# A change to a kernel

A Trainium2 kernel in raw Bass. Each change is traced through the code before it is run; then its result is given, and at the end why.

## The inputs

From the reference program:

~~~python
D_MODEL = 1024
BATCH = 1
SEQ = 256
DEPTH = 2
PLE_DIM = 256
D_FF = 2816
LN_EPS = 1e-5
DEEPNORM_ALPHA = (2 * DEPTH) ** 0.25
DEEPNORM_BETA = (8 * DEPTH) ** -0.25
MACARON_W = 0.5
RW_HEADS = 8
RW_HEAD = 64
RW_WIDTH = RW_HEADS * RW_HEAD
RW_DECAY_LORA = 64
RW_AAA_LORA = 64
RW_GATE_LORA = 160
RW_GN_EPS = 1e-5 * RW_HEAD
GLA_HEADS = 4
GLA_DK = 64
GLA_DV = 128
GLA_GATE_LORA = 16
GLA_GATE_NORM = 16.0
GLA_CHUNK = 64
GDN_HEADS = 4
GDN_DK = 128
GDN_DV = 128
GDN_CONV = 4
GDN_CHUNK = 64
HEAD_NORM_EPS = 1e-6
L2_EPS = 1e-6
N_BRANCH = 3
BRANCH_WIDTH = 512
RW_SPLITS = (RW_WIDTH, RW_WIDTH, RW_WIDTH, RW_DECAY_LORA, RW_AAA_LORA, RW_GATE_LORA)
GLA_SPLITS = (GLA_HEADS * GLA_DK, GLA_HEADS * GLA_DK, GLA_HEADS * GLA_DV, GLA_GATE_LORA, GLA_HEADS * GLA_DV)
GDN_QKV = GDN_HEADS * (2 * GDN_DK + GDN_DV)
GDN_SPLITS = (GDN_QKV, GDN_HEADS, GDN_HEADS, GDN_HEADS * GDN_DV)
RW_IN = sum(RW_SPLITS)
D_IN = sum(GROUP_SPLITS)
GRID_W = 64
CTX_LEN = 256
N_MIXERS = 2
def setup_inputs(seed=0):
    out = dict(first_inputs(seed))
    for name, value in second_inputs(seed + 1).items():
        if name != "x":
            out[name + "_2"] = value
    return out
def setup_inputs(seed=0):
    import zlib
    import numpy as np
    out = dict(_drawn_inputs(seed))
    spreads = {}
    factors = {'rw_w2': 8.0,
     'rw_a0': 8.0,
     'rw_a2': 3.638,
     'rw_k_k': 8.0,
     'rw_k_a': 8.0,
     'rw_r_k': 3.361,
     'rw_gn_g': 8.0,
     'rw_gn_b': 8.0,
     'gla_gk_w2': 8.0,
     'gla_norm_g': 8.0,
     'gdn_a_log': 3.57,
     'gdn_norm_g': 8.0,
     'ctx_2': 2.802,
     'norm_mix_w_2': 3.761,
     'attn_q_norm_2': 8.0,
     'attn_k_norm_2': 8.0,
     'hgrn_out_norm_2': 6.819,
     'norm_ffn_w_2': 3.311}
    for name, (base, spread) in spreads.items():
        noise = np.random.default_rng([zlib.crc32(name.encode()), seed]).standard_normal(out[name].shape)
        drawn = base * np.exp(spread * noise) if base else spread * noise
        out[name] = jnp.asarray(drawn.astype(out[name].dtype))
    for name, factor in factors.items():
        out[name] = (out[name] * factor).astype(out[name].dtype)
    return out
~~~

## The kernel

This version passes the check below. Parts that the changes do not touch are left out, as marked.

~~~python
from contextlib import ExitStack
import numpy as np
import concourse.bass as bass
from concourse import mybir
F32 = mybir.dt.float32
U32 = mybir.dt.uint32
ACT = mybir.ActivationFunctionType
ALU = mybir.AluOpType
AX = mybir.AxisListType
P = 128
D = 1024
KT = D // P
SEQ = 256
# ... lines 14 to 21 left out
RING = 3
# ... lines 23 to 31 left out
        self.wait_ge, self.sem_inc = eng.wait_ge, eng.sem_inc
    def up(self, sem, n=1):
        self.raised[sem.name] = self.raised.get(sem.name, 0) + n
        return n
    def sent(self, sem):
        return self.raised[sem.name]
    def due(self, sem, n=1):
        self.seen[sem.name] = self.seen.get(sem.name, 0) + n
        return self.seen[sem.name]
class Banks:
    def __init__(self, banks, filled, freed):
        self.banks, self.filled, self.freed = banks, filled, freed
        self.opened = self.taken = 0
    def next_free(self):
        return self.opened + 1
    def free_bank(self):
        self.opened += 1
        return self.banks[(self.opened - 1) % len(self.banks)]
    def next_filled(self):
        return self.taken + 1
    def filled_bank(self):
        self.taken += 1
        return self.banks[(self.taken - 1) % len(self.banks)]
def constants():
# ... lines 56 to 74 left out
    for name, m in parts.items():
        at[name] = (n, m.shape[1])
        cols.append(m.astype(np.float32))
# ... lines 78 to 82 left out
def two_blocks(nc, a, out):
    ctx = ExitStack()
    with ctx:
        def sb(name, shape, dt=F32):
            return ctx.enter_context(nc.sbuf_tensor(name, shape, dt))
        def sem(name):
            return ctx.enter_context(nc.semaphore(name))
        L_ready = sem("L_ready")
        PT_ready = sem("PT_ready")
# ... lines 92 to 94 left out
        act_step = sem("act_step")
# ... lines 96 to 132 left out
        dve_step = sem("dve_step")
# ... lines 134 to 172 left out
        max_ready = sem("max_ready")
# ... lines 174 to 179 left out
        p_T_ready = sem("p_T_ready")
        p_landed = sem("p_landed")
        ple_ready = sem("ple_ready")
# ... lines 183 to 188 stand in the diff
        qk_std_ready = sem("qk_std_ready")
        qk_tile_ready = sem("qk_tile_ready")
        qk_tile_turned = sem("qk_tile_turned")
# ... lines 192 to 230 left out
        products_kept = sem("products_kept")
        quarter_silu = sem("quarter_silu")
        x_sums = sem("x_sums")
# ... lines 234 to 240 stand in the diff
        xtok = sb("xtok", [P, 2, D])
        ctok = sb("ctok", [P, 2, D])
        xT = sb("xT", [P, KT, 512])
# ... lines 244 to 267 left out
        arena = sb("arena", [P, arena_cols])
# ... lines 269 to 279 left out
        block = ctx.enter_context(nc.Block())
# ... lines 281 to 288 left out
        def sp_program(eng):
            sp = Side(eng)
            blocks = [0]
            def load(*parts):
                n = blocks[0]
                eng.wait_ge(block_used, sp.due(block_used))
                for k0, c0, src in parts:
                    kk, w = src.shape[1], src.shape[2]
                    if k0 is None:
                        dst = ring[:, n % RING].rearrange("p k n -> p (k n)")[:, 0:kk * w].rearrange(
                            "p (k n) -> p k n", n=w)
                    else:
                        dst = ring[:, n % RING, k0:k0 + kk, c0:c0 + w]
                    eng.dma_start(dst, src).then_inc(block_landed[n % RING], 16)
                blocks[0] += 1
                block_parts.append(len(parts))
            def ffn(w_gate, g0, w_up, u0, w_down, modulation=None, marks=(), streams=1):
                mine = []
                ffn_blocks.append(mine)
                for b in range(FT // 2):
                    mine.append(blocks[0])
# ... lines 310 to 312 left out
                for half in range(2 * streams):
                    for k0 in range(0, FT, 8):
                        mine.append(blocks[0])
                        load((0, 0, k_rows(w_down, 512 * (half % 2), 512)[:, k0:min(k0 + 8, FT)]))
# ... lines 317 to 360 left out
        class Tensor(Side):
# ... lines 362 to 366 left out
            def mm(self, o, lhsT, rhs, start=True, stop=True):
                return self.e.matmul(o, lhsT, rhs, start=start, stop=stop, skip_group_check=True)
            def turn(self, o, x, n=P):
                return self.e.transpose(o, x, ident[0:n, 0:n])
# ... lines 371 to 388 left out
        def pe_turn_x(pe, tts, banks):
            for tt, src in tts:
                pe.wait_ge(x_ready, pe.due(x_ready))
                for q in range(2):
                    pe.wait_ge(banks[q].freed, banks[q].next_free())
                    bank = banks[q].free_bank()
                    for k in range(4):
                        kt = 4 * q + k
                        mm = pe.turn(bank[:, k * P:(k + 1) * P], src[:, kt * P:(kt + 1) * P])
                        if k == 3:
                            mm.then_inc(banks[q].filled, 1)
        def pe_T(pe, blk, banks, c0, widths, T=SEQ, x=None):
            x = xT if x is None else x
            per = 512 // T
            for g in range(0, len(widths), per):
                pe.wait_ge(banks.freed, banks.next_free())
                bank = banks.free_bank()
                mine = widths[g:g + per]
                for j, w in enumerate(mine):
                    for k in range(KT):
# ... lines 409 to 412 left out
                        if j == len(mine) - 1 and k == KT - 1:
                            mm.then_inc(banks.filled, 1)
                    c0 += w
        def pe_tok(pe, blk, banks, c0, w, lhs, tts=(0, 1), K=KT, start=True, last=True, opened=None):
            if opened is None:
                opened = []
                for _ in tts:
                    pe.wait_ge(banks.freed, banks.next_free())
                    opened.append(banks.free_bank())
            for tt, bank in zip(tts, opened):
                for k in range(K):
# ... lines 424 to 426 left out
                    if last and k == K - 1:
                        mm.then_inc(banks.filled, 1)
# ... lines 429 to 485 left out
        def pe_ffn7(pe, between, in_down=None):
# ... lines 487 to 529 left out
            for half in range(2 * w.streams):
                s, h = half // 2, 2 * passes_before(f) + half
                banks = psum[0:4] if half % 2 else psum[4:8]
# ... lines 533 to 570 left out
        def act_ffn7(act, between, in_down=None, between_streams=None):
# ... lines 572 to 595 left out
            for half in range(2 * w.streams):
# ... lines 597 to 601 left out
                banks = psum[0:4] if half % 2 else psum[4:8]
                act.wait_ge(down_products, 7 * h + 1)
                act.wait_ge(down_read, h)
                e.copy(w.kept[:, 0], banks[0][:, 0:256]).then_inc(down_kept, act.up(down_kept))
                act.wait_ge(down_kept, act.sent(down_kept))
                act.wait_ge(down_products, 7 * h + 4)
                e.copy(w.kept[:, 1], banks[3][:, 0:256]).then_inc(down_kept, act.up(down_kept))
# ... lines 609 to 635 left out
        def dve_ffn7(dve, apply, early_rows=None, in_down=None):
# ... lines 637 to 685 left out
            for half in range(2 * w.streams):
# ... lines 687 to 689 left out
                banks = psum[0:4] if half % 2 else psum[4:8]
# ... lines 691 to 705 left out
                def add(out_, a_, b_, done=dve_step):
                    v.tensor_tensor(out_, a_, b_, ALU.add).then_inc(done, dve.up(done))
                    dve.wait_ge(done, dve.sent(done))
# ... lines 709 to 740 left out
        def dve_residual_norm(dve, scale, gated=None, early=None):
# ... lines 742 to 775 left out
        def dve_normalize(dve, x, tt):
# ... lines 777 to 783 left out
            v.reciprocal(small[:, 4:5], small[:, 3:4]).then_inc(dve_step, dve.up(dve_step))
# ... lines 785 to 802 left out
        def dve_layer_norm(dve, l, n, scale, gated=None, early=None):
# ... lines 804 to 828 left out
        def act_ln_turn(act, l, n, tt, qs, between=None):
            for q in qs:
                act.wait_ge(to_act.filled, to_act.next_filled())
                bank = to_act.filled_bank()
                for k in range(4):
                    g, b = ln_gb(l, n, 4 * q + k)
                    ins = act.e.activation(xT[:, 4 * q + k, tt * P:(tt + 1) * P], bank[:, k * P:(k + 1) * P], ACT.Identity,
                                           scale=g, bias=b)
                    done = to_act.freed if k == 3 else act_step
                    ins.then_inc(done, act.up(done))
                    act.wait_ge(done, act.sent(done))
# ... lines 840 to 845 left out
        def dve_ln_turn(dve, l, n, tt, q):
            dve.wait_ge(to_dve.filled, to_dve.next_filled())
            bank = to_dve.filled_bank()
            for k in range(4):
# ... lines 850 to 852 left out
                done = to_dve.freed if k == 3 else dve_step
                ins.then_inc(done, dve.up(done))
                dve.wait_ge(done, dve.sent(done))
# ... lines 856 to 1068 left out
        def act_gate(act, half, tt, first=None, last=None):
# ... lines 1070 to 1083 left out
        def pe_branch(pe, between=None, turn_last=False):
            def turn(tt):
                pe.wait_ge(branch_ready, pe.due(branch_ready))
                pe.wait_ge(to_dve.freed, to_dve.next_free())
                bank = to_dve.free_bank()
                for k in range(4):
                    mm = pe.turn(bank[:, k * P:(k + 1) * P], br_tok[:, tt, k * P:(k + 1) * P])
                    if k == 3:
                        mm.then_inc(to_dve.filled, 1)
# ... lines 1093 to 1188 left out
        def act_mix(act, l):
# ... lines 1190 to 1201 left out
            for tt in range(2):
                act.wait_ge(to_act.filled, to_act.next_filled())
                bank = to_act.filled_bank()
                act.e.copy(gla_v[:, tt], bank[:]).then_inc(to_act.freed, act.up(to_act.freed))
# ... lines 1206 to 1213 left out
            act.e.copy(gla_lo[0:16, :], bank[0:16, 0:SEQ]).then_inc(to_act.freed, act.up(to_act.freed))
            act.wait_ge(to_act.freed, act.sent(to_act.freed))
            act.sem_inc(gla_in_ready, act.up(gla_in_ready))
            for tt in range(2):
                act.wait_ge(to_act.filled, to_act.next_filled())
                bank = to_act.filled_bank()
                act.e.copy(gdn_ab[:, tt], bank[:, 0:8]).then_inc(to_act.freed, act.up(to_act.freed))
# ... lines 1221 to 1241 left out
        def act_rwkv_inputs(act):
# ... lines 1243 to 1250 left out
            for dst, col, ready in ((sw, W0, sw_ready), (bT, A0, a_ready)):
                for pair in range(2):
                    act.wait_ge(to_act.filled, to_act.next_filled())
                    bank = to_act.filled_bank()
                    for j in range(2):
                        hp = 2 * pair + j
                        ins = act.e.activation(dst[:, hp], bank[:, j * SEQ:(j + 1) * SEQ], ACT.Sigmoid,
                                               bias=cols[:, col + hp:col + hp + 1])
# ... lines 1259 to 1265 left out
            for tt in range(2):
                act.wait_ge(to_act.filled, to_act.next_filled())
                bank = to_act.filled_bank()
                act.e.copy(g_tok[:, tt], bank[:]).then_inc(to_act.freed, act.up(to_act.freed))
                act.wait_ge(to_act.freed, act.sent(to_act.freed))
            act.sem_inc(g_ready, act.up(g_ready))
        def act_rwkv_exps(act):
            act.wait_ge(L_ready, act.due(L_ready))
            act.e.activation(eiL[:], eL[:], ACT.Exp, scale=RWK_C).then_inc(act_step, act.up(act_step))
            act.wait_ge(act_step, act.sent(act_step))
            act.e.activation(eL[:], eL[:], ACT.Exp, scale=-RWK_C).then_inc(act_step, act.up(act_step))
            act.wait_ge(act_step, act.sent(act_step))
            act.e.activation(eLx[:], eLx[:], ACT.Exp, scale=-RWK_C).then_inc(expL_ready, act.up(expL_ready))
# ... lines 1279 to 1519 left out
        def dve_solve(dve, AT, Tm, Um, Am):
# ... lines 1521 to 1532 left out
            for l in range(1, len(LEVELS)):
                for b in range(2):
# ... lines 1535 to 1537 left out
                    X = Tm[:, 4 * b:4 * b + 4]
# ... lines 1539 to 1541 left out
                    X = Um[:, 4 * b:4 * b + 4]
# ... lines 1543 to 1554 left out
        CHUNKS = (slice(0, C), slice(C, 2 * C))
# ... lines 1556 to 1590 left out
        def pe_rwkv(pe):
# ... lines 1592 to 1616 left out
            for tt in range(2):
# ... lines 1618 to 1652 left out
                for c in range(2):
# ... lines 1654 to 1658 left out
                    for h in range(8):
                        hp, par = h // 2, h % 2
# ... lines 1661 to 1677 left out
                    for h in range(8):
                        hp, par = h // 2, h % 2
# ... lines 1680 to 1685 left out
                    if (tt, c) != (1, 1):
                        pe.wait_ge(to_dve.freed, to_dve.next_free())
                        bank = to_dve.free_bank()
                        for h in range(8):
                            hp, par = h // 2, h % 2
# ... lines 1691 to 1716 left out
        def act_gla(act):
# ... lines 1718 to 1724 left out
            act.e.activation(gtmp, gtmp, ACT.Exp, scale=-1.0).then_inc(act_step, act.up(act_step))
            act.wait_ge(act_step, act.sent(act_step))
            act.e.activation(gtmp, gtmp, ACT.Ln, bias=1.0).then_inc(gk_log_ready, act.up(gk_log_ready))
            act.wait_ge(gk_log_ready, act.sent(gk_log_ready))
            act.wait_ge(gb_ready, act.due(gb_ready))
            act.e.activation(gE, gb, ACT.Exp, scale=1.0 / 16).then_inc(act_step, act.up(act_step))
            act.wait_ge(act_step, act.sent(act_step))
            act.e.activation(gkend, gkend, ACT.Exp, scale=1.0 / 16).then_inc(gE_ready, act.up(gE_ready))
# ... lines 1733 to 1737 left out
            for l, h in enumerate(LEVELS):
                fq, fk = halves(gF, h, True)
                act.wait_ge(diff_ready, act.due(diff_ready))
                act.e.activation(fq, fq, ACT.Exp, scale=1.0 / 16).then_inc(act_step, act.up(act_step))
                act.wait_ge(act_step, act.sent(act_step))
                act.e.activation(fk, fk, ACT.Exp, scale=-1.0 / 16).then_inc(decay_ready, act.up(decay_ready))
# ... lines 1744 to 1747 left out
        def dve_gla(dve):
# ... lines 1749 to 1778 left out
            for par in range(2):
                r_ = slice(64 * par, 64 * par + 64)
                v.tensor_tensor(gQb[r_, par], q[r_], gE[r_], ALU.mult).then_inc(dve_step, dve.up(dve_step))
# ... lines 1782 to 1803 left out
            for l, h in enumerate(LEVELS):
                dve.wait_ge(decay_ready, dve.due(decay_ready))
                for i, (dst, src) in enumerate(((gQ, q), (gkF, k))):
                    ins = v.tensor_tensor(halves(dst, h, True)[i], halves(src, h, True)[i], halves(gF, h, True)[i],
                                          ALU.mult)
                    done = level_ready if i else dve_step
                    ins.then_inc(done, dve.up(done))
                    dve.wait_ge(done, dve.sent(done))
# ... lines 1812 to 1860 left out
        def pe_gla(pe):
# ... lines 1862 to 1903 left out
            for tt in range(2):
                for c in range(2):
# ... lines 1906 to 1909 left out
                    for h in range(4):
                        hp, par = h // 2, h % 2
# ... lines 1912 to 1921 left out
                    for h in range(4):
                        hp, par = h // 2, h % 2
# ... lines 1924 to 1953 left out
        def act_gdn(act):
            e = act.e
            act.wait_ge(softplus_in_ready, act.due(softplus_in_ready))
            e.copy(dspread[0:8], ident[0:8, 0:8].unsqueeze(2).broadcast_to([8, 8, P])).then_inc(act_step, act.up(act_step))
            act.wait_ge(act_step, act.sent(act_step))
            e.activation(ea_s, ab_par[:, 0], ACT.Exp).then_inc(act_step, act.up(act_step))
            act.wait_ge(act_step, act.sent(act_step))
            e.activation(sp_s, sp_s, ACT.Exp, scale=-1.0).then_inc(act_step, act.up(act_step))
            act.wait_ge(act_step, act.sent(act_step))
            e.activation(sp_s, sp_s, ACT.Ln, bias=1.0).then_inc(softplus_log_ready, act.up(softplus_log_ready))
# ... lines 1964 to 1971 left out
            e.activation(ddec[:], ddec[:], ACT.Exp).then_inc(act_step, act.up(act_step))
            act.wait_ge(act_step, act.sent(act_step))
            e.activation(eG_s, G_s, ACT.Exp).then_inc(act_step, act.up(act_step))
            act.wait_ge(act_step, act.sent(act_step))
            e.activation(kend_s, kend_s, ACT.Exp).then_inc(act_step, act.up(act_step))
            act.wait_ge(act_step, act.sent(act_step))
            e.activation(eend_s, eend_s, ACT.Exp).then_inc(ddecay_ready, act.up(ddecay_ready))
# ... lines 1979 to 1995 left out
        def dve_conv(dve):
            v = nc.vector
            for t in range(12):
# ... lines 1999 to 2009 left out
                for s in (1, 2, 3):
                    ins = v.scalar_tensor_tensor(out=y[:, s:], in0=x[:, 0:SEQ - s], scalar=tap(3 - s), in1=y[:, s:],
                                                 op0=ALU.mult, op1=ALU.add)
                    done = conv_ready if s == 3 else dve_step
                    ins.then_inc(done, dve.up(done))
                    dve.wait_ge(done, dve.sent(done))
# ... lines 2016 to 2022 left out
        def dve_gdn(dve):
# ... lines 2024 to 2070 left out
            v.reciprocal(dss[0:8], dss[0:8]).then_inc(dnorm_inverse_ready, dve.up(dnorm_inverse_ready))
# ... lines 2072 to 2332 left out
        def act_ple_keep(act, dst, f, half, tt):
            act.wait_ge(to_act.filled, to_act.next_filled())
            bank = to_act.filled_bank()
            act.e.activation(dst[:, half, tt], bank[:], f).then_inc(to_act.freed, act.up(to_act.freed))
# ... lines 2337 to 2395 left out
        def pe_ada_turn(pe):
# ... lines 2397 to 2399 left out
            pe.turn(bank[:, 0:P], ada_rows[:, pe.ada % 2]).then_inc(to_act.filled, 1)
# ... lines 2401 to 2408 left out
        def act_ada_product(act, home=False):
            act.wait_ge(to_act.filled, to_act.next_filled())
            bank = to_act.filled_bank()
            act.e.copy(ada_rows[:, act.ada_rows % 2], bank[:, 0:P]).then_inc(to_act.freed, act.up(to_act.freed))
# ... lines 2413 to 2437 left out
        def act_turn_c(act):
# ... lines 2439 to 2449 left out
            act.e.copy(ln_cols, bank[:, 0:P]).then_inc(to_act.freed, act.up(to_act.freed))
# ... lines 2451 to 2481 left out
        def act_norm_evict(act, l, which, streams):
            for s in streams:
                for q in range(4):
                    act.wait_ge(to_act.filled, to_act.next_filled())
                    bank = to_act.filled_bank()
                    for j in range(2):
                        kt = 2 * q + j
                        sh = mod[:, l, (SH1, SH2)[which] * KT + kt, s:s + 1]
                        ins = act.e.activation(xT[:, kt, s * SEQ:(s + 1) * SEQ], bank[:, j * SEQ:(j + 1) * SEQ],
                                               ACT.Identity, scale=Amod[:, l, which, kt, s:s + 1], bias=sh)
# ... lines 2492 to 2498 left out
        def dve_rstd(dve, tt):
# ... lines 2500 to 2510 left out
            v.reciprocal(small[:, 4:5], small[:, 3:4]).then_inc(dve_step, dve.up(dve_step))
            dve.wait_ge(dve_step, dve.sent(dve_step))
        def dve_norm_tile(dve, s, tt, homes=None):
# ... lines 2514 to 2530 left out
        def dve_gate_diagonals(dve, l, which, streams, diag):
            for i, (s, q) in enumerate(gate_groups(streams)):
                k0 = which * KT + 4 * q
                ins = nc.vector.tensor_tensor(
                    diag[:, i].rearrange("p (k n) -> p k n", k=4), ident.unsqueeze(1).broadcast_to([P, 4, P]),
                    mod[:, l, k0:k0 + 4, s:s + 1].broadcast_to([P, 4, P]), ALU.mult)
# ... lines 2537 to 2548 left out
        def act_gate_rows(act, streams):
            for s, q in gate_groups(streams):
                act.wait_ge(to_act.filled, to_act.next_filled())
                bank = to_act.filled_bank()
                ins = act.e.copy(lnp[:, s, q * 512:(q + 1) * 512], bank[:])
# ... lines 2554 to 2556 left out
        def ffn_gated_residual(dve, tmp, norm=None):
            v = nc.vector
            def apply(s, half, tt, y, complete):
                if s == half == tt == 0:
                    dve.wait_ge(gate_rows_ready, dve.due(gate_rows_ready))
                c_ = slice(half * 512, (half + 1) * 512)
# ... lines 2563 to 2574 left out
        def pe_gate_rows(pe, streams, diag, banks=to_dve):
            for i in range(2 * len(streams)):
                pe.wait_ge(diag_ready, pe.due(diag_ready))
                pe.wait_ge(banks.freed, banks.next_free())
                bank = banks.free_bank()
                mm = pe.mm(bank[:], ones, diag[:, i])
                mm.then_inc(banks.filled, 1)
        def dve_gated_tile(dve, s, tt, half, tmp):
            v = nc.vector
            c_ = slice(half * 512, (half + 1) * 512)
# ... lines 2585 to 2605 left out
        gtmp7 = at(F_END + 2048 + 1536, 512)
        t = Bump(0)
        QKH = 20
# ... lines 2609 to 2620 stand in the diff
        am = at(t.o + QKH * 64 + P, 64)
        adiag = at(t.o + QKH * 64 + P + 64, 4, 512)
        QKV_ORDER = (2, 3, 0, 1)
        def pe_attention(pe):
            pe.wait_ge(xT_ready, pe.due(xT_ready))
            blks = []
            for n in range(5):
                for b in range(3 if n < 4 else 0):
                    if n == 0:
                        blks.append(pe.block())
                    pe_tok(pe, blks[b], to_act, 0, 512 if b < 2 else 256, x_lhs, (QKV_ORDER[n],))
# ... lines 2632 to 2635 left out
                    pe_norm_mod(pe, (0,))
                    continue
                if n == 1:
# ... lines 2639 to 2646 stand in the diff
                            o = (4 * q + k) * P
                            mm = pe.turn(bank[:, k * P:(k + 1) * P], src[:, o:o + P])
                            if k == 0:
# ... lines 2650 to 2652 left out
                if n == 3:
                    for tt in range(4):
                        pe_tok(pe, blks[2], to_act, 256, 256, x_lhs, (tt,))
# ... lines 2656 to 2723 stand in the diff
                if n < 4:
                    tt = QKV_ORDER[n]
                    for half in range(2):
                        act.wait_ge(to_act.filled, to_act.next_filled())
                        bank = to_act.filled_bank()
                        ins = e.copy(qk_tok[:, tt, half * 512:(half + 1) * 512], bank[:])
# ... lines 2730 to 2733 left out
                    e.copy(qk_tok[:, tt, 1024:1280], bank[:, 0:256]).then_inc(to_act.freed, act.up(to_act.freed))
                    act.wait_ge(to_act.freed, act.sent(to_act.freed))
                    act.sem_inc(qkv_ready, act.up(qkv_ready))
                if n == 0:
# ... lines 2738 to 2745 stand in the diff
                                         bank[:].rearrange("p (k t) -> p k t", k=4))
                            ins.then_inc(to_act.freed, act.up(to_act.freed))
                            act.wait_ge(to_act.freed, act.sent(to_act.freed))
                    act.sem_inc(qk_tile_turned, act.up(qk_tile_turned))
                if n < 4:
                    act.wait_ge(qk_var_ready, act.due(qk_var_ready))
                    e.activation(am[:, 0:20], am[:, 0:20], ACT.Sqrt).then_inc(qk_std_ready, act.up(qk_std_ready))
                    act.wait_ge(qk_std_ready, act.sent(qk_std_ready))
                if n == 3:
                    for tt in range(4):
                        act.wait_ge(to_act.filled, to_act.next_filled())
                        bank = to_act.filled_bank()
                        e.copy(av_tok[:, tt], bank[:, 0:256]).then_inc(to_act.freed, act.up(to_act.freed))
                        act.wait_ge(to_act.freed, act.sent(to_act.freed))
# ... lines 2760 to 2812 stand in the diff
                dve.wait_ge(qkv_ready, dve.due(qkv_ready))
                x = qk_tok[:, tt].rearrange("p (h n) -> p h n", n=64)
# ... lines 2815 to 2817 left out
                v.tensor_reduce(am[:, 0:20], sq3, AX.X, ALU.add).then_inc(dve_step, dve.up(dve_step))
                dve.wait_ge(dve_step, dve.sent(dve_step))
                ins = v.tensor_scalar(am[:, 0:20], am[:, 0:20], 1.0 / 64, 1e-6, ALU.mult, ALU.add)
# ... lines 2821 to 2823 left out
                v.reciprocal(am[:, 20:40], am[:, 0:20]).then_inc(dve_step, dve.up(dve_step))
                dve.wait_ge(dve_step, dve.sent(dve_step))
                ins = v.tensor_tensor(x, x, am[:, 20:40].unsqueeze(2).broadcast_to([P, QKH, 64]), ALU.mult)
# ... lines 2827 to 2834 left out
                if tt < 2:
                    x5 = qk_tok[:, tt].rearrange("p (h x e n) -> p h x e n", x=2, e=2, n=16)
                    x1, x2 = x5[:, :, :, 0], x5[:, :, :, 1]
                    n = QKH * 32
                    def table(i):
                        o = (2 * tt + i) * 32
                        return rope[:, o:o + 32].rearrange("p (x n) -> p x n", x=2).unsqueeze(1).broadcast_to([P, QKH, 2, 16])
# ... lines 2842 to 2853 left out
                    dve.wait_ge(dve_step, dve.sent(dve_step))
                    v.tensor_tensor(x2, tmp(2), tmp(3), ALU.add).then_inc(dve_step, dve.up(dve_step))
# ... lines 2856 to 2926 stand in the diff
        hz = [u(2, KT, SEQ), u(2, KT, SEQ)]
        hq = u(KT * SEQ)
# ... lines 2929 to 2966 left out
        def pe_hgrn(pe):
# ... lines 2968 to 2983 left out
            def first_state(back, values):
# ... lines 2985 to 2988 left out
                for b in range(2):
                    pe.wait_ge(to_dve.freed, to_dve.next_free())
                    bank = to_dve.free_bank()
                    for j in range(4):
                        s_ = slice((4 * b + j) * P, (4 * b + j + 1) * P)
# ... lines 2994 to 3016 left out
            for l in range(1 + len(LEVELS)):
                late_unit(l)
                pe.wait_ge(level_ready, pe.due(level_ready))
                for tt in range(2):
                    pe.wait_ge(to_dve.freed, to_dve.next_free())
                    bank = to_dve.free_bank()
                    for h in range(KT):
                        for c, r_ in enumerate(CHUNKS):
# ... lines 3025 to 3032 left out
            def inside_chunks(tt):
                for b in range(2):
                    pe.wait_ge(to_act.freed, to_act.next_free())
                    bank = to_act.free_bank()
                    readout[tt].append(bank)
                    for j in range(4):
                        h = 4 * b + j
                        for r_ in CHUNKS:
# ... lines 3041 to 3103 left out
        def act_hgrn(act):
            e = act.e
            def evict(dst, f=None):
                act.wait_ge(to_act.filled, to_act.next_filled())
                bank = to_act.filled_bank()
                src = bank[:] if len(dst.shape) == 2 else bank[:].rearrange("p (a t) -> p a t", a=2)
# ... lines 3110 to 3122 left out
            def ctx_decay():
                act.wait_ge(ctx_diff_ready, act.due(ctx_diff_ready))
                e.activation(hQ, hQ, ACT.Exp).then_inc(ctx_decay_ready, act.up(ctx_decay_ready))
# ... lines 3126 to 3157 left out
            def decay(back, h, q_half, diff, ready):
                q_part, k_part = halves(hF[back], h, not back)
                act.wait_ge(diff, ready)
                e.activation(q_part, q_part, ACT.Exp).then_inc(act_step, act.up(act_step))
                act.wait_ge(act_step, act.sent(act_step))
                e.activation(k_part, k_part, ACT.Exp, scale=-1.0).then_inc(decay_ready, act.up(decay_ready))
# ... lines 3164 to 3169 left out
            for back in range(2):
                act.wait_ge(gb_ready, act.due(gb_ready))
                e.activation(hkend[back], hkend[back], ACT.Exp).then_inc(gE_ready, act.up(gE_ready))
                act.wait_ge(gE_ready, act.sent(gE_ready))
            for back in range(2):
                e.activation(hF[back], hb[back], ACT.Exp).then_inc(gE_ready, act.up(gE_ready))
# ... lines 3176 to 3217 left out
        def dve_hgrn(dve):
# ... lines 3219 to 3224 left out
            def step(ins, done=dve_step):
                ins.then_inc(done, dve.up(done))
                dve.wait_ge(done, dve.sent(done))
# ... lines 3228 to 3370 left out
        def act_parameters(act):
# ... lines 3372 to 3374 left out
            act.e.copy(cols[:], bank[:, 0:P]).then_inc(act_step, act.up(act_step))
            act.wait_ge(act_step, act.sent(act_step))
            act.e.copy(lbc[:, 0:16], bank[:, P:P + 16]).then_inc(to_act.freed, act.up(to_act.freed))
# ... lines 3378 to 3380 left out
            act.e.activation(lbc[:, 0:16], lbc[:, 0:16], ACT.Exp).then_inc(lb_exp_ready, act.up(lb_exp_ready))
# ... lines 3382 to 3404 left out
        def dve_parameters(dve):
# ... lines 3406 to 3429 left out
            v.reciprocal(m_, m_).then_inc(dve_step, dve.up(dve_step))
# ... lines 3431 to 3616 left out
~~~

## The check

Each version is built for the chip and then run in the instruction-level simulator with its race detector on. The run must end, and the outputs must be finite and agree with the reference within bounds. A version can fail by a data race, a semaphore race, a deadlock, NaN or inf, wrong values, a read of memory that it has not written, or a refusal by the build. The simulator fills memory that was never written with NaN and refuses most reads of bytes that still belong to an earlier tile.

## Change 1, to the kernel above

~~~diff
--- before.py
+++ after.py
@@ -183,6 +183,11 @@
         pool_step = sem("pool_step")
         probs_ready = sem("probs_ready")
         probs_scaled = sem("probs_scaled")
+        probs_turned = sem("probs_turned")
+        scores_read = sem("scores_read")
+        scores_ready = sem("scores_ready")
+        values_kept = sem("values_kept")
+        values_weighed = sem("values_weighed")
         qkT_ready = sem("qkT_ready")
         qk_norm_landed = sem("qk_norm_landed")
         qk_ready = sem("qk_ready")
@@ -234,7 +239,8 @@
         xT_dve_ready = sem("xT_dve_ready")
         xn_ready = sem("xn_ready")
         block_landed = [sem(f"block_landed{i}") for i in range(RING)]
-        psum = [ctx.enter_context(nc.psum_tensor(f"bank{i}", [P, 512], F32)) for i in range(8)]
+        bank_all = ctx.enter_context(nc.psum_tensor("bank", [P, 8, 512], F32))
+        psum = [bank_all[:, i] for i in range(8)]
         to_dve = Banks(psum[:4], dve_bank_filled, dve_bank_freed)
         to_act = Banks(psum[4:], act_bank_filled, act_bank_freed)
         ring = sb("ring", [P, RING, 8, 512])
@@ -2609,12 +2615,12 @@
         oT = t(8, 512)
         qk_tok = t(4, QKH * 64)
         av_tok = t(4, 256)
-        kz = t(8, P)
-        kTz = t(8, 512)
+        kk = t(4, P)
+        kT = t(4, 512)
         qT = oT
         Pb = t(2, 2, 512)
         t(2, 4, SEQ)
-        PT = qk_tok[:].rearrange("p a n -> p (a n)")[:, 0:4 * 4 * SEQ].rearrange("p (u k t) -> p u k t", u=4, k=4)
+        PT = qk_tok[:].rearrange("p a n -> p (a n)")[:, 0:4 * 4 * SEQ].rearrange("p (u r n) -> p u r n", u=4, r=2)
         asq = at(t.o, QKH * 64)
         rope_t = Pb[:].rearrange("p a b c -> p (a b c)")
         qkn = at(t.o + QKH * 64, 2, 64)
@@ -2639,8 +2645,8 @@
                     pe_gate_rows(pe, (0, 1), adiag)
                     pe.wait_ge(xT_ready, pe.due(xT_ready))
                 pe.wait_ge(qk_tile_ready, pe.due(qk_tile_ready))
-                for src in (qk_tok[:, QKV_ORDER[n - 1]], kz[:].rearrange("p a b -> p (a b)")):
-                    for q in range(2):
+                for src, nq in ((qk_tok[:, QKV_ORDER[n - 1]], 2), (kk[:].rearrange("p a b -> p (a b)"), 1)):
+                    for q in range(nq):
                         pe.wait_ge(to_act.freed, to_act.next_free())
                         bank = to_act.free_bank()
                         for k in range(4):
@@ -2656,68 +2662,67 @@
                     pe.used()
             pe.wait_ge(qkT_ready, pe.due(qkT_ready))
             units = attention_units()
-            score_banks.clear()
+            pe.wait_ge(to_act.freed, to_act.next_free() + 3)
+            pe.wait_ge(to_dve.freed, to_dve.next_free() + 3)
             def scores(u):
-                h, s = units[u]
-                kvp = 2 * (h // 4) + h % 2
-                if s == 0:
-                    for qt in range(2):
-                        pe.wait_ge(to_act.freed, to_act.next_free())
-                        bank = to_act.free_bank()
-                        score_banks.append((to_act.opened, bank))
-                        mm = pe.mm(bank[:], qT[:, h // 2, qt * P:(qt + 1) * P], kTz[:, kvp])
-                        mm.then_inc(to_act.filled, 1)
-                else:
-                    pe.wait_ge(to_act.freed, to_act.next_free())
-                    bank = to_act.free_bank()
-                    score_banks.append((to_act.opened, bank))
-                    for qt in range(2):
-                        mm = pe.mm(bank[:, qt * SEQ:(qt + 1) * SEQ], qT[:, h // 2, SEQ + qt * P:SEQ + (qt + 1) * P],
-                                   kTz[:, kvp, SEQ:512])
-                        if qt:
-                            mm.then_inc(to_act.filled, 1)
+                i, s, qt = units[u]
+                if u >= 2:
+                    pe.wait_ge(scores_read, u - 1)
+                for q in (qt,) if s == 0 else range(2):
+                    for par, r_ in enumerate(CHUNKS):
+                        bank = score_pair(u)[:, par]
+                        o = bank if s == 0 else bank[:, q * SEQ:(q + 1) * SEQ]
+                        mm = pe.mm(o, qT[r_, i, s * SEQ + q * P:s * SEQ + (q + 1) * P], kT[r_, i // 2, s * SEQ:512])
+                mm.then_inc(scores_ready, 1)
             def turn_probs(u):
-                h, s = units[u]
-                pe.wait_ge(probs_scaled, pe.due(probs_scaled))
-                nk = 4 if s == 0 else 2
-                for k0 in range(0, nk, 2):
-                    pe.wait_ge(to_act.freed, to_act.next_free())
-                    bank = to_act.free_bank()
-                    for k in range(k0, k0 + 2):
-                        for qt in range(2):
-                            o = (k - k0) * SEQ + qt * P
-                            src = Pb[:, u % 2, qt, k * P:(k + 1) * P] if s == 0 else \
-                                Pb[:, u % 2, 0, qt * SEQ + k * P:qt * SEQ + (k + 1) * P]
-                            mm = pe.turn(bank[:, o:o + P], src)
-                            if k > k0 and qt:
-                                mm.then_inc(to_act.filled, 1)
-            def weigh_pair(u):
-                h, s = units[u]
-                pe.wait_ge(PT_ready, pe.due(PT_ready, 2))
-                nk = 4 if s == 0 else 2
-                pe.wait_ge(to_dve.freed, to_dve.next_free())
-                bank = to_dve.free_bank()
+                i, s, qt = units[u]
+                pe.wait_ge(probs_scaled, u + 1)
+                if u:
+                    pe.wait_ge(PT_ready, 2 * u)
+                for par in range(2):
+                    for k in range(4):
+                        o = k * P if s == 0 else k % 2 * SEQ + k // 2 * P
+                        mm = pe.turn(turn_pair[:, par, k * P:(k + 1) * P], Pb[:, u % 2, par, o:o + P])
+                    mm.then_inc(probs_turned, 1)
+            def weigh(u):
+                i, s, qt = units[u]
+                n = 8 * s + i
+                bank = psum[n % 2]
+                pe.wait_ge(PT_ready, 2 * u + 2)
+                if n >= 2 and qt == 0:
+                    pe.wait_ge(values_kept, n - 1)
+                g_ = slice(i // 2 * 64, (i // 2 + 1) * 64)
+                nk, w = (4, P) if s == 0 else (2, SEQ)
                 for k in range(nk):
-                    tt = k if s == 0 else 2 + k
-                    for par in range(2):
-                        mm = pe.mm(bank[64 * par:64 * par + 64, 0:SEQ], av_tok[:, tt, (h // 4) * 64:(h // 4 + 1) * 64],
-                                   PT[:, (u + par) % 4, k], k == 0, k == nk - 1)
-                mm.then_inc(to_dve.filled, 1)
-            for u in range(len(units) + 2):
+                    for par, r_ in enumerate(CHUNKS):
+                        mm = pe.mm(bank[r_, qt * P:qt * P + w], av_tok[:, 2 * s + k, g_], PT[:, u % 4, par, k * w:(k + 1) * w],
+                                   k == 0, k == nk - 1)
+                if s or qt:
+                    mm.then_inc(values_weighed, 1)
+            for u in range(len(units) + 3):
                 if u < len(units):
                     scores(u)
-                if 1 <= u <= len(units):
-                    turn_probs(u - 1)
-                if u >= 3 and u % 2:
-                    weigh_pair(u - 3)
+                if 2 <= u < len(units) + 2:
+                    turn_probs(u - 2)
+                if u >= 3:
+                    weigh(u - 3)
             pe.wait_ge(oT_ready, pe.due(oT_ready))
             for half in range(2):
                 blk = pe.block()
                 pe_tok(pe, blk, to_dve, 0, 512, lambda k, tt: oT[:, k, tt * P:(tt + 1) * P], (0, 1, 2, 3))
                 pe.used()
-        score_banks = []
         def attention_units():
-            return [(h, s) for s in range(2) for h in range(16)]
+            return [(i, 0, qt) for i in range(8) for qt in range(2)] + [(i, 1, 0) for i in range(8)]
+        def score_pair(u):
+            return bank_all[:, 4 + 2 * (u % 2):6 + 2 * (u % 2)]
+        turn_pair = bank_all[:, 2:4]
+        def by_query(u, x):
+            n = 2 if units_stream(u) == 0 else 4
+            return x[:, 4 * (u % 2):4 * (u % 2) + n]
+        def units_stream(u):
+            return int(u >= 16)
+        def probs(u, j):
+            return Pb[:, u % 2, j] if units_stream(u) == 0 else Pb[:, u % 2, j // 2, j % 2 * SEQ:(j % 2 + 1) * SEQ]
         def act_attention(act):
             e = act.e
             for n in range(5):
@@ -2738,8 +2743,8 @@
                     act_norm_evict(act, 0, 0, (0,))
                 else:
                     t0 = QKV_ORDER[n - 1] * P
-                    for dst in (qT, kTz):
-                        for q in range(2):
+                    for dst, nq in ((qT, 2), (kT, 1)):
+                        for q in range(nq):
                             act.wait_ge(to_act.filled, to_act.next_filled())
                             bank = to_act.filled_bank()
                             ins = e.copy(dst[:, 4 * q:4 * q + 4, t0:t0 + P],
@@ -2760,53 +2765,36 @@
             act.sem_inc(qkT_ready, act.up(qkT_ready))
             units = attention_units()
             def exps(u):
-                h, s = units[u]
-                if s:
-                    act.wait_ge(max_ready, act.due(max_ready))
-                if s == 0:
-                    for qt in range(2):
-                        act.wait_ge(max_ready, act.due(max_ready))
-                        act.wait_ge(to_act.filled, to_act.next_filled())
-                        bank = to_act.filled_bank()
-                        ins = e.activation(Pb[:, u % 2, qt], bank[:], ACT.Exp, scale=0.125,
-                                           bias=am[:, 4 * (u % 2) + 2 + qt:4 * (u % 2) + 3 + qt],
-                                           accum_out=am[:, 8 + 2 * (u % 2) + qt:9 + 2 * (u % 2) + qt])
-                        ins.then_inc(to_act.freed, act.up(to_act.freed))
-                        act.wait_ge(to_act.freed, act.sent(to_act.freed))
-                        act.sem_inc(probs_ready, act.up(probs_ready))
-                else:
-                    act.wait_ge(to_act.filled, to_act.next_filled())
-                    bank = to_act.filled_bank()
-                    for qt in range(2):
-                        ins = e.activation(Pb[:, u % 2, 0, qt * SEQ:(qt + 1) * SEQ], bank[:, qt * SEQ:(qt + 1) * SEQ],
-                                           ACT.Exp, scale=0.125,
-                                           bias=am[:, 4 * (u % 2) + 2 + qt:4 * (u % 2) + 3 + qt],
-                                           accum_out=am[:, 8 + 2 * (u % 2) + qt:9 + 2 * (u % 2) + qt])
-                        if qt:
-                            ins.then_inc(to_act.freed, act.up(to_act.freed))
-                            act.wait_ge(to_act.freed, act.sent(to_act.freed))
-                        else:
-                            ins.then_inc(act_step, act.up(act_step))
-                            act.wait_ge(act_step, act.sent(act_step))
-                    act.sem_inc(probs_ready, act.up(probs_ready))
+                i, s, qt = units[u]
+                if u >= 2:
+                    act.wait_ge(probs_turned, 2 * u - 2)
+                act.wait_ge(scores_ready, u + 1)
+                act.wait_ge(max_ready, act.due(max_ready))
+                bias, total = by_query(u, am[:, 0:8]), by_query(u, am[:, 8:16])
+                for j in range(2 if s == 0 else 4):
+                    src = score_pair(u)[:, j] if s == 0 else score_pair(u)[:, j // 2, j % 2 * SEQ:(j % 2 + 1) * SEQ]
+                    ins = e.activation(probs(u, j), src, ACT.Exp, scale=0.125, bias=bias[:, j:j + 1],
+                                       accum_out=total[:, j:j + 1])
+                    if j < (1 if s == 0 else 3):
+                        ins.then_inc(act_step, act.up(act_step))
+                        act.wait_ge(act_step, act.sent(act_step))
+                ins.then_inc(scores_read, act.up(scores_read))
+                act.wait_ge(scores_read, act.sent(scores_read))
+                act.sem_inc(probs_ready, act.up(probs_ready))
             def keep_PT(u):
-                h, s = units[u]
-                for k0 in range(0, 4 if s == 0 else 2, 2):
-                    act.wait_ge(to_act.filled, to_act.next_filled())
-                    bank = to_act.filled_bank()
-                    ins = e.copy(PT[:, u % 4, k0:k0 + 2], bank[:].rearrange("p (k t) -> p k t", k=2))
-                    ins.then_inc(to_act.freed, act.up(to_act.freed))
-                    act.wait_ge(to_act.freed, act.sent(to_act.freed))
-                act.sem_inc(PT_ready, act.up(PT_ready))
-            for u in range(len(units) + 1):
+                for par in range(2 if units[u][1] == 0 else 1):
+                    act.wait_ge(probs_turned, 2 * u + par + 1)
+                    ins = e.copy(PT[:, u % 4, par], turn_pair[:, par])
+                    ins.then_inc(act_step, act.up(act_step))
+                    act.wait_ge(act_step, act.sent(act_step))
+                    act.sem_inc(PT_ready, act.up(PT_ready))
+            for u in range(len(units) + 2):
+                if u >= 2:
+                    keep_PT(u - 2)
                 if u < len(units):
                     exps(u)
-                if u >= 1:
-                    keep_PT(u - 1)
         def dve_attention(dve):
             v = nc.vector
-            v.memset(kz[:], 0.0).then_inc(dve_step, dve.up(dve_step))
-            dve.wait_ge(dve_step, dve.sent(dve_step))
             dve_gate_diagonals(dve, 0, GT1, (0, 1), adiag)
             dve.wait_ge(qk_norm_landed, dve.due(qk_norm_landed, 32))
             for tt in QKV_ORDER:
@@ -2856,71 +2844,59 @@
                     dve.wait_ge(dve_step, dve.sent(dve_step))
                 if tt != QKV_ORDER[0]:
                     dve.wait_ge(qk_tile_turned, dve.due(qk_tile_turned))
-                kzv = kz[:].rearrange("p (g r) n -> p g r n", r=2)
-                for par in range(2):
-                    ins = v.tensor_copy(kzv[:, :, par, 64 * par:64 * par + 64], x[:, 16:20])
-                    ins.then_inc(dve_step, dve.up(dve_step))
-                    dve.wait_ge(dve_step, dve.sent(dve_step))
+                ins = v.tensor_copy(kk[:].rearrange("p g (r n) -> p g r n", r=2),
+                                    x[:, 16:20].unsqueeze(2).broadcast_to([P, 4, 2, 64]))
+                ins.then_inc(dve_step, dve.up(dve_step))
+                dve.wait_ge(dve_step, dve.sent(dve_step))
                 dve.sem_inc(qk_tile_ready, dve.up(qk_tile_ready))
                 if tt == QKV_ORDER[0]:
                     dve_keep_gate_rows(dve, (0, 1))
             dve.wait_ge(qk_tile_turned, dve.due(qk_tile_turned))
             units = attention_units()
-            banks = list(score_banks)
             def maxes(u):
-                h, s = units[u]
-                o = 4 * (u % 2)
-                if s == 0:
-                    for qt in range(2):
-                        n, bank = banks.pop(0)
-                        dve.wait_ge(to_act.filled, n)
-                        ins = v.tensor_reduce(am[:, o + qt:o + qt + 1], bank[:], AX.X, ALU.max)
-                        ins.then_inc(dve_step, dve.up(dve_step))
-                        dve.wait_ge(dve_step, dve.sent(dve_step))
-                        ins = v.tensor_scalar(am[:, o + 2 + qt:o + 3 + qt], am[:, o + qt:o + qt + 1], -0.125, None, ALU.mult)
-                        ins.then_inc(max_ready, dve.up(max_ready))
-                        dve.wait_ge(max_ready, dve.sent(max_ready))
-                else:
-                    n, bank = banks.pop(0)
-                    dve.wait_ge(to_act.filled, n)
-                    ins = v.tensor_reduce(am[:, o:o + 2], bank[:].rearrange("p (a b) -> p a b", a=2), AX.X, ALU.max)
-                    ins.then_inc(dve_step, dve.up(dve_step))
-                    dve.wait_ge(dve_step, dve.sent(dve_step))
-                    ins = v.tensor_scalar(am[:, o + 2:o + 4], am[:, o:o + 2], -0.125, None, ALU.mult)
-                    ins.then_inc(max_ready, dve.up(max_ready))
-                    dve.wait_ge(max_ready, dve.sent(max_ready))
+                dve.wait_ge(scores_ready, u + 1)
+                src = score_pair(u)
+                if units[u][1]:
+                    src = src.rearrange("p r (q n) -> p r q n", q=2)
+                ins = v.tensor_reduce(by_query(u, am[:, 16:24]), src, AX.X, ALU.max)
+                ins.then_inc(dve_step, dve.up(dve_step))
+                dve.wait_ge(dve_step, dve.sent(dve_step))
+                ins = v.tensor_scalar(by_query(u, am[:, 0:8]), by_query(u, am[:, 16:24]), -0.125, None, ALU.mult)
+                ins.then_inc(max_ready, dve.up(max_ready))
+                dve.wait_ge(max_ready, dve.sent(max_ready))
             def scale(u):
-                h, s = units[u]
-                o = 2 * (u % 2)
-                r = am[:, 12 + o:14 + o]
-                for qt in range(2):
-                    if s == 0 or qt == 0:
-                        dve.wait_ge(probs_ready, dve.due(probs_ready))
-                        part = slice(qt, qt + 1) if s == 0 else slice(0, 2)
-                        v.reciprocal(r[:, part], am[:, 8 + o:10 + o][:, part]).then_inc(dve_step, dve.up(dve_step))
-                        dve.wait_ge(dve_step, dve.sent(dve_step))
-                    pv = Pb[:, u % 2, qt] if s == 0 else Pb[:, u % 2, 0, qt * SEQ:(qt + 1) * SEQ]
-                    ins = v.tensor_scalar(pv, pv, r[:, qt:qt + 1], None, ALU.mult)
-                    if qt:
-                        ins.then_inc(probs_scaled, dve.up(probs_scaled))
-                        dve.wait_ge(probs_scaled, dve.sent(probs_scaled))
-                    else:
-                        ins.then_inc(dve_step, dve.up(dve_step))
-                        dve.wait_ge(dve_step, dve.sent(dve_step))
-            def keep_o(u):
-                h, s = units[u]
-                dve.wait_ge(to_dve.filled, to_dve.next_filled())
-                bank = to_dve.filled_bank()
-                ins = v.tensor_copy(oT[:, h // 2, s * SEQ:(s + 1) * SEQ], bank[:, 0:SEQ])
-                ins.then_inc(to_dve.freed, dve.up(to_dve.freed))
-                dve.wait_ge(to_dve.freed, dve.sent(to_dve.freed))
-            for u in range(len(units) + 3):
+                r = by_query(u, am[:, 24:32])
+                dve.wait_ge(probs_ready, dve.due(probs_ready))
+                v.reciprocal(r, by_query(u, am[:, 8:16])).then_inc(dve_step, dve.up(dve_step))
+                dve.wait_ge(dve_step, dve.sent(dve_step))
+                n = 2 if units[u][1] == 0 else 4
+                for j in range(n):
+                    ins = v.tensor_scalar(probs(u, j), probs(u, j), r[:, j:j + 1], None, ALU.mult)
+                    done = probs_scaled if j == n - 1 else dve_step
+                    ins.then_inc(done, dve.up(done))
+                dve.wait_ge(dve_step, dve.sent(dve_step))
+                dve.wait_ge(probs_scaled, dve.sent(probs_scaled))
+            def keep_PT(u):
+                dve.wait_ge(probs_turned, 2 * u + 2)
+                v.tensor_copy(PT[:, u % 4, 1], turn_pair[:, 1]).then_inc(dve_step, dve.up(dve_step))
+                dve.wait_ge(dve_step, dve.sent(dve_step))
+                dve.sem_inc(PT_ready, dve.up(PT_ready))
+            def keep_o(n):
+                dve.wait_ge(values_weighed, n + 1)
+                ins = v.tensor_copy(oT[:, n % 8, n // 8 * SEQ:(n // 8 + 1) * SEQ], psum[n % 2][:, 0:SEQ])
+                ins.then_inc(values_kept, dve.up(values_kept))
+                dve.wait_ge(values_kept, dve.sent(values_kept))
+            for u in range(len(units) + 4):
                 if u < len(units):
                     maxes(u)
-                if u >= 4 and u % 2 == 0:
-                    keep_o(u - 4)
-                if u < len(units):
-                    scale(u)
+                if 1 <= u <= len(units):
+                    scale(u - 1)
+                if u >= 2 and u - 2 < len(units) and units[u - 2][1]:
+                    keep_PT(u - 2)
+                if u >= 4:
+                    i, s, qt = units[u - 4]
+                    if s or qt:
+                        keep_o(8 * s + i)
             dve.sem_inc(oT_ready, dve.up(oT_ready))
             dve_gated_residual(dve, (0, 1), gtmp_row, lambda: dve_T(dve, dve.ffns, 0))
         u = Bump(0)
~~~

### Trace

1. The hunks in order.
- Five semaphores are added.
- Eight PSUM tensors become one `bank_all` [P,8,512], with `psum` a list of views.
- `kz`/`kTz` shrink to `kk` [P,4,128] and `kT` [P,4,512], and `PT` is reshaped to four slots by 2 by 512.
- PE turns one bank of keys per tile, not two.
- The PE unit loop uses K=64 score matmuls into banks 4..7, turns into banks 2..3 and values into banks 0..1.
- Helpers `score_pair`, `turn_pair`, `by_query` and `probs` appear.
- ACT key eviction, `exps` and `keep_PT` are rewritten.
- The `kz` memset goes and a duplicated key copy comes.
- DVE `maxes`, `scale` and `keep_o` are rewritten, and a `keep_PT` comes.

2. PSUM size: 8 x 512 x 4 = 16 KiB per partition, all eight banks. `bank_all[:, i]` gives a [P,512] view of bank i. Each matmul output is at most 512 fp32 in one bank, and old uses such as `bank[:, a:b]` index a view legally.

3. Does the arena shrink misplace anything? 512 + 2048 = 2560 columns fewer, so `Pb`, `am`, `adiag` and `qkn` move down. The lines that order the DMA into `qkn` against an earlier user are left out. The printed lines show no new overlap.

4. Are the keys right? `kk` takes `x[:, 16:20].unsqueeze(2)` broadcast to [P,4,2,64], and its destination has the same shape. Every element of `kk` is written, so the absent memset leaves no NaN. One turn bank holds groups 0..3, and partition 64r+d of `kT[:, g]` holds component d. Head 2i+par needs group (2i+par)//4 = i//2, as used. PE fills 2+1 banks per tile and ACT takes 2+1.

5. Do direct banks collide with the rotating ones? The first rotating wait, `next_free()`, can pass before any eviction, so four credits exist. Waiting `next_free() + 3` is opened+4, meaning every opened bank has been evicted. ACT evicts keys and `av_tok` before it gets to the units, and DVE evicts the gate rows at the first tile. The wait is reachable and sufficient.

6. Score matmuls. Operands `qT[r_]` and `kT[r_]` share partitions 0..63 or 64..127. The Trainium skill's PSUM page warns that different row tiles may not write one bank at once. Here par 0 writes the first bank of the pair and par 1 the second, for both q in stream 1, so the row tiles never share a bank.

7. Score bank reuse. At u=2 PE waits `scores_read` 1, raised by the last exp of unit 0. That exp waited `max_ready`, so the DVE reduce of banks 4,5 is finished too. At u=23 the wait is 22, raised by unit 21. DVE and ACT never read one pair at once, since exps(u) waits for max u.

8. `am` slots: bias 0:8, totals 8:16, maxima 16:24, inverses 24:32, four apart by parity. maxes(2) overwrites bias 0:2 only after `scores_ready` 3, behind exps(0). exps(2) overwrites the totals after `probs_turned` 2, behind `probs_scaled` 1, hence after the reciprocal. Safe.

9. The stream 1 reduce: `src.rearrange("p r (q n) -> p r q n", q=2)` is [P,2,2,256], while the output `by_query` is [P,4]. Is this refused? Counts agree, 4 results, and order r*2+q matches j in `probs`. Whether the builder insists on equal dimensions is not printed. Stream 0 has [P,2,512] into [P,2], an exact match. Reading two banks in one DVE instruction is allowed by the Trainium skill's advanced details page. This stays a residual risk.

10. `scale` leaves out the wait between its `tensor_scalar` instructions. Could PE see `probs_scaled` with part j=0 unfinished? The parts are disjoint slices of `Pb`, and `r` is waited for first. The Trainium skill's TensorE page calls the Vector queue strict FIFO, and the signal is on completion of the last part. There is no read of one part by another. Minor risk only.

11. Turns. Stream 1 source offset `k % 2 * SEQ + k // 2 * P` gives k=0..3: 0, 256, 128, 384. Destination 0..255 then holds key tile 0 for both query tiles, and 256..511 key tile 1. weigh reads `k * w` with w=256: correct. Stream 0 is four key tiles of 128 by one query tile: correct.

12. `PT_ready` has two raisers in stream 1. Could a wait pass on the wrong increments? Unit 16 waits 34 in weigh. DVE can raise for unit 17 only after `probs_turned` 36, whose turns waited `PT_ready` 34. Each unit adds exactly two, and no wait asks for an odd value, so every wait needs both parts.

13. Turn banks: PE writes 2,3 for unit u after `PT_ready` 2u, when all copies are complete. ACT reads bank 2 while PE writes bank 3, which are different banks; in stream 1 DVE reads 3 while ACT reads 2. `PT` slot u%4: weigh(u-4) stands ahead of turn(u) on PE, and matmuls complete in order.

14. Values. Bank n%2: at n=2, qt=0, PE waits `values_kept` 1, so n=0 is copied. At n=15 the wait is 14. Starts at qt=1 clear the bits of the bank's quadrants but not the qt=0 data, which is already complete. Par 0 and par 1 sit in separate quadrants. `values_weighed` reaches 8 after stream 0 and 16 at the end, matching `n + 1`.

15. `qT` is `oT`. keep_o(i) writes columns 0:256 of block i after both its units are weighed; stream 1 reads 256:512. No later reader is hit.

16. Deadlock: PE u=2 does scores(2) (needs exps(0)), then turn(0) (needs scale(0), DVE step 1). ACT step 2 keeps PT 0 before exps(2), which needs `probs_turned` 2. In the middle, u=18: turn(16) needs scale(16) at DVE step 17; DVE step 18 runs maxes(18), scale(17), keep_PT(16), all already supplied. At the end, PE u=26 weighs 23, ACT keeps 23 at 25, DVE keeps PT 23 at 25 and output 15 at 27. All ranges close.

17. After the loop, `oT_ready` follows the last value copy, so banks 0..3 are quiet before `pe_tok`.

18. No fault is certain. The riskiest new access is the shared turn pair with two raisers, closed by `pe.wait_ge(PT_ready, 2 * u)`. What remains is the unequal rank in step 9 and the unseen DMA ordering in step 3. The forecast is a pass.

Verdict before the run: it passes the check (chance of passing: 72 in 100).

### Result

The version passed the check. It also gave the right result on a Trainium2 chip.

## Why change 1 passed

A near version failed with a data race:

~~~text
RaceCondition: Single-core race (core 0)
WRITE(arena) without proper synchronization with prior op READ(arena) which is PE instruction #8489, but this WRITE is only synchronized with PE instructions through #8488.
Prior Instruction I-10749 :  PE Matmult out=[dt.float32@bank_set+1536:[[4096, 128], [1, 128]]] in=[dt.float32@cst_set:[[1745, 128], [1, 128]], dt.float32@arena_set+13312:[[26944, 128], [1, 128]]] start_tensor_calc=True stop_tensor_calc=True is_transpose=True tile_size=(128, 128) tile_position=(0, 0) 
[cut]
~~~

From that version to this one:

~~~diff
--- before.py
+++ after.py
@@ -2767,4 +2767,6 @@
             def exps(u):
                 i, s, qt = units[u]
+                if u >= 2:
+                    act.wait_ge(probs_turned, 2 * u - 2)
                 act.wait_ge(scores_ready, u + 1)
                 act.wait_ge(max_ready, act.due(max_ready))
@@ -2871,8 +2873,7 @@
                 for j in range(n):
                     ins = v.tensor_scalar(probs(u, j), probs(u, j), r[:, j:j + 1], None, ALU.mult)
-                    if j < n - 1:
-                        ins.then_inc(dve_step, dve.up(dve_step))
-                dve.wait_ge(dve_step, dve.sent(dve_step))
-                ins.then_inc(probs_scaled, dve.up(probs_scaled))
+                    done = probs_scaled if j == n - 1 else dve_step
+                    ins.then_inc(done, dve.up(done))
+                dve.wait_ge(dve_step, dve.sent(dve_step))
                 dve.wait_ge(probs_scaled, dve.sent(probs_scaled))
             def keep_PT(u):
~~~

The easiest place to break is reuse of `Pb`, which has two slots, `u % 2`. `exps(u)` overwrites the slot that `turn_probs(u - 2)` reads. In units 0 to 15, ACT's own `keep_PT` waits for both parts of the turn. In the later units it runs `for par in range(2 if units[u][1] == 0 else 1)`, so it waits only for `2 * u + 1`, the par 0 turns; DVE takes par 1. From unit 18 on, neither `scores_ready` nor `max_ready` covers the par 1 turns, because PE issues `scores(u)` before `turn_probs(u - 2)` and DVE runs `maxes(u)` before `keep_PT(u - 2)`.

The added line is `act.wait_ge(probs_turned, 2 * u - 2)`. It equals 2(u-2)+2, so both halves are turned first; for unit 18 it asks for 34.

The near version lacked it. Its message names a transpose into bank offset 1536 (bank 3, hence par 1) reading arena+13312. By the layout `Pb` starts at 12800, so 13312 is slot 0, par 1. Sync reached only #8488, likely the last par 0 turn. The writer is cut; likely it is an ACT Exp, first possible at unit 18. The rule, from the message: a write must be ordered after every earlier read of the same bytes by another engine. The other differing hunk is likely inert.

The trace in hindsight. The forecast was right, but the deciding risk was only touched. Step 8 used "after `probs_turned` 2", the very wait at issue, to protect the totals in `am`; no step tested `Pb` slot reuse where ACT keeps only par 0. Step 18 named the turn pair as riskiest, while the near run points at `Pb`. Recounted: scores wait 22 at unit 23, `PT_ready` 34 for unit 16, `values_weighed` 8 then 16, last trips 26, 25 and 27 all agree. The result settles step 9's doubt over the [P,4] output and step 3's doubt, for this build, over the left-out DMA ordering. Step 5's four credits rested on left-out lines.

To carry over. When a copy-out is split between two engines for only some loop trips, check that the engine that overwrites the source buffer still waits for the half it no longer copies, in exactly those trips.
